# A change to a kernel

A Trainium2 kernel in raw Bass. Each change is traced through the code before it is run; then its result is given, and at the end why.

## The inputs

From the reference program:

~~~python
D_MODEL = 1024
BATCH = 1
SEQ = 256
DEPTH = 1
HEAD_DIM = 64
MIX_WIDTH = D_MODEL
A_HEADS = (MIX_WIDTH // 2) // HEAD_DIM
A_KV_HEADS = 2
B_HEADS = (MIX_WIDTH - A_HEADS * HEAD_DIM) // HEAD_DIM
B_KV_HEADS = 2
A_W = A_HEADS * HEAD_DIM
A_KV_W = A_KV_HEADS * HEAD_DIM
B_W = B_HEADS * HEAD_DIM
B_KV_W = B_KV_HEADS * HEAD_DIM
IN_WIDTH = A_W + 2 * A_KV_W + B_W + 2 * B_KV_W
Q_BLOCK = 128
WINDOW = 128
GRID_W = 64
ROPE_THETA = 10000.0
REL_BUCKETS = 32
REL_MAX_DIST = 128
N_GROUPS = 4
EXPERTS_PER_GROUP = 8
TOP_K = 2
D_EXPERT = D_MODEL // 2
EPS = 1e-6
NEG_INF = -1e30
kernel_name = "hymba_axial_window_hmoe_encoder"
_drawn_inputs = setup_inputs
def setup_inputs(seed: int = 0) -> dict:
    key = jax.random.key(seed)
    ks = jax.random.split(key, 20)
    L, D, F = DEPTH, D_MODEL, D_EXPERT
    G, E = N_GROUPS, EXPERTS_PER_GROUP
    nrm = lambda k, shape, scale: jax.random.normal(k, shape, jnp.float32) * scale
    return {
        "x": nrm(ks[0], (BATCH, SEQ, D), 1.0),
        "norm1_g": 1.0 + nrm(ks[1], (L, D), 0.02),
        "w_in": nrm(ks[2], (L, D, IN_WIDTH), D ** -0.5),
        "qn_g": 1.0 + nrm(ks[3], (L, HEAD_DIM), 0.02),
        "kn_g": 1.0 + nrm(ks[4], (L, HEAD_DIM), 0.02),
        "sink": nrm(ks[5], (L, B_HEADS), 0.5),
        "rel_bias": nrm(ks[6], (REL_BUCKETS, B_HEADS), 0.5),
        "gnorm_a": 1.0 + nrm(ks[7], (L, A_W), 0.02),
        "gnorm_b": 1.0 + nrm(ks[8], (L, B_W), 0.02),
        "w_o": nrm(ks[9], (L, MIX_WIDTH, D), MIX_WIDTH ** -0.5),
        "norm2_g": 1.0 + nrm(ks[10], (L, D), 0.02),
        "w_group": nrm(ks[11], (L, D, G), D ** -0.5),
        "b_group": nrm(ks[12], (L, G), 0.01),
        "w_expert": nrm(ks[13], (L, D, G * E), D ** -0.5),
        "b_expert": nrm(ks[14], (L, G * E), 0.01),
        "w_gate": nrm(ks[15], (L, G, E, D, F), D ** -0.5),
        "w_up": nrm(ks[16], (L, G, E, D, F), D ** -0.5),
        "w_down": nrm(ks[17], (L, G, E, F, D), F ** -0.5),
        "final_g": 1.0 + nrm(ks[18], (D,), 0.02),
    }
def setup_inputs(seed=0):
    import zlib
    import numpy as np
    out = dict(_drawn_inputs(seed))
    spreads = {}
    factors = {'kn_g': 4.1,
     'sink': 8.0,
     'gnorm_a': 9.588,
     'gnorm_b': 10.763,
     'b_group': 26.473,
     'b_expert': 34.55,
     'final_g': 8.332,
     'norm2_g': 4.556}
    for name, (base, spread) in spreads.items():
        noise = np.random.default_rng([zlib.crc32(name.encode()), seed]).standard_normal(out[name].shape)
        drawn = base * np.exp(spread * noise) if base else spread * noise
        out[name] = __import__('jax').numpy.asarray(drawn.astype(out[name].dtype))
    for name, factor in factors.items():
        out[name] = (out[name] * factor).astype(out[name].dtype)
    return out
~~~

## The kernel

This version passes the check below. Parts that the changes do not touch are left out, as marked.

~~~python
from contextlib import ExitStack
import numpy as np
import concourse.bass as bass
from concourse import mybir
F32 = mybir.dt.float32
I32 = mybir.dt.int32
BF16 = mybir.dt.bfloat16
ALU = mybir.AluOpType
ACT = mybir.ActivationFunctionType
AX_X = mybir.AxisListType.X
P = 128
D = 1024
S = 256
TT = S // P
HD = 64
KC = D // P
# ... lines 17 to 24 left out
EPS = 1e-6
# ... lines 26 to 31 left out
LAST_PIECES = (((0, 1), 0, D), ((2,), 0, D), ((3,), 0, D // 2), ((3,), D // 2, D))
# ... lines 33 to 38 left out
C_ID, C_UP, C_ONE, C_IOTA = 0, 128, 256, 384
# ... lines 40 to 50 left out
    half = HD // 2
# ... lines 52 to 71 left out
def bcast(ap, axis, n):
    v = ap.unsqueeze(axis)
    shape = list(v.shape)
    shape[axis] = n
    return v.broadcast_to(shape)
# ... lines 77 to 87 left out
def build_encoder(nc, x, x_cols, gain_cols, norm1_g, w_in, qn_g, kn_g, sink, rel_bias, gnorm_a, gnorm_b, w_o, norm2_g,
# ... lines 89 to 98 left out
    with ExitStack() as ctx:
        def sb(name, cols, dt=F32, parts=P):
            return ctx.enter_context(nc.sbuf_tensor(name, [parts, cols], dt))
        def sem(name):
# ... lines 103 to 105 left out
        region_x = sb("region_x", 2048)
        region_q = sb("region_q", 2560)
        cst = sb("cst", C_ALL)
        stat = sb("stat", 212)
        ident = cst[:, C_ID:C_ID + P]
        upper = cst[:, C_UP:C_UP + P]
        ones = cst[:, C_ONE:C_ONE + P]
        iota1 = cst[:, C_IOTA:C_IOTA + CAP]
        order8 = cst[:, C_ORD:C_ORD + 8]
        tie_row = cst[0:EXPERTS, C_TIE:C_TIE + EXPERTS]
# ... lines 116 to 122 stand in the diff
        region_s = slots[SOFTMAX_SLOT][:, 2048:4096]
        early = slots[EARLY_SLOT]
        bias_sb = early[:, 0:3072].rearrange("p (h j) -> p h j", h=8)
        rope_c = early[:, 3072:3328].rearrange("p (a t d) -> p a t d", a=2, t=TT)
        rope_s = early[:, 3328:3584].rearrange("p (a t d) -> p a t d", a=2, t=TT)
        gains = early[:, 3584:3712].rearrange("p (a d) -> p a d", a=2)
        gswap = early[:, 3712:3840].rearrange("p (a d) -> p a d", a=2)
        rope_in = early[:, 3840:4096]
        cos = rope_in[:, 0:TT * HD].rearrange("p (t d) -> p t d", t=TT)
# ... lines 132 to 147 stand in the diff
        silu_sb = region_q[:, 1024:1536]
        pick = region_q[:, 1536:1792].rearrange("p (t s) -> p t s", t=TT)
        pick_w = region_q[:, 1792:2048].rearrange("p (t s) -> p t s", t=TT)
        place_w = [region_q[:, 2048 + 256 * b:2304 + 256 * b] for b in range(2)]
# ... lines 152 to 158 stand in the diff
        line_sb = region_p[0:8, 1024:1536]
        final_out = slots[TAIL_SLOT][:, 0:2048].rearrange("p (t d) -> p t d", t=TT)
        h_sum = slots[TAIL_SLOT][:, 2048:4096].rearrange("p (t d) -> p t d", t=TT)
        probsT = region_s[:].rearrange("p (b k l q) -> p b k l q", b=2, k=TT, l=4)
        h_junk = region_q[:, 0:512].bitcast(BF16)
        final_gb = slots[TAIL_SLOT + 1][:, 0:D]
        gT = sb("gT", 32)
        g2_rows = gT[:, 16:24]
        final_g_cols = gT[:, 24:32]
        router_w = region_q[:, 2048:2048 + KC * 36].rearrange("p (c n) -> p c n", c=KC)
# ... lines 169 to 176 left out
        neg_half = stat[:, 0:16]
        ssx, rstd1, rstd1_8 = stat[:, 16:18], stat[:, 18:20], stat[:, 20:22]
        ssq = [stat[:, 24 + 8 * t:32 + 8 * t] for t in range(TT)]
        rq = [stat[:, 40 + 8 * t:48 + 8 * t] for t in range(TT)]
        ssk = stat[:, 56:60].rearrange("p (t h) -> p t h", t=TT)
        rk = stat[:, 60:64].rearrange("p (t h) -> p t h", t=TT)
        neg_max = stat[:, 64:96].rearrange("p (s l) -> p s l", s=8)
        row_max = stat[:, 96:128].rearrange("p (s l) -> p s l", s=8)
# ... lines 185 to 191 stand in the diff
        at = [0]
        def scratch(n):
# ... lines 194 to 212 left out
        ps = [ctx.enter_context(nc.psum_tensor(f"bank{b}", [P, 512], F32)) for b in range(8)]
        GATE, UP, GD0, GD1, Y0, Y1, Y2, Y3 = range(8)
        COUNTS, PICKS0, RANKS, ORDER = Y0, Y1, Y2, Y3
        consts_in, x_in, small_in, line_stored, bias_in, gain_in = map(sem, ("consts_in", "x_in", "small_in", "line_stored", "bias_in", "gain_in"))
        xT_in = [sem(f"xT_in{k}") for k in range(4)]
        x1_in, onehot_in, router_in, router_w_in = map(sem, ("x1_in", "onehot_in", "router_in", "router_w_in"))
        w_in_in = [sem(f"w_in_in{c}") for c in range(KC)]
        w_o_in = [sem(f"w_o_in{g}") for g in range(2)]
        rope_in_sem, w_qa_in = sem("rope_in"), sem("w_qa_in")
        gate_pieces, up_half, down_pieces, first_pieces_in, second_pieces_in = map(
            sem, ("gate_pieces", "up_half", "down_pieces", "first_pieces_in", "second_pieces_in"))
        gate_refill_in, up_refill_in, down_refill_in = map(sem, ("gate_refill_in", "up_refill_in", "down_refill_in"))
        last_in = [sem(f"last_down_in{c}") for c in range(len(LAST_PIECES))]
        slot_in = [sem(f"slot_in{s}") for s in range(RING)]
        line_ready, line_cut, line_masked = map(sem, ("line_ready", "line_cut", "line_masked"))
# ... lines 228 to 235 stand in the diff
        k_squared, ssk_ready, final_g_turned, final_g_cut = map(sem, ("k_squared", "ssk_ready", "final_g_turned", "final_g_cut"))
        dve_chain, pool_chain = sem("dve_chain"), sem("pool_chain")
        pick_ready, pick_w_ready, gathered, picks_turned, xg_act, xg_dve = map(
            sem, ("pick_ready", "pick_w_ready", "gathered", "picks_turned", "xg_act", "xg_dve"))
        gate_done, up_done, silu_done, act_done, act_turned, hT_ready = map(sem, ("gate_done", "up_done", "silu_done", "act_done", "act_turned", "hT_ready"))
        down_done, y_ready, place_ready, scattered, summed = map(
            sem, ("down_done", "y_ready", "place_ready", "scattered", "summed"))
        ov_turned, ov_nT, ov_free, ov_in, ov_gu, ov_silu, ov_act, ov_act_turned, ov_hT, ov_y, ov_added = map(
            sem, ("ov_turned", "ov_nT", "ov_free", "ov_in", "ov_gu", "ov_silu", "ov_act", "ov_act_turned", "ov_hT", "ov_y", "ov_added"))
        ssf_ready, mean_ready, rstdf_ready, gained_t0, gained_t1, out_ready, act_out, stored = map(
            sem, ("ssf_ready", "mean_ready", "rstdf_ready", "gained_t0", "gained_t1", "out_ready", "act_out", "stored"))
        ordered = sem("ordered")
        ranks_turned, ranks_cut, places_ready, ranks_sorted, sorted_ready, order_ready = map(
            sem, ("ranks_turned", "ranks_cut", "places_ready", "ranks_sorted", "sorted_ready", "order_ready"))
        KV, QB, QA = range(3)
        STEPS = [(g, jg, qt) for g in (1, 0) for qt in range(TT) for jg in range(2)]
        block = ctx.enter_context(nc.Block())
        @block.sync
        def _(sp):
# ... lines 255 to 264 left out
            sp.dma_start(w_o_sb[1], w_o_c[:, 4:8, :]).then_inc(w_o_in[1], 16)
            def load(u, m, a, expert):
                f = fill_at(u, m, a)
                s = fill_slot(f)
                src = (gate_e, up_e, down_e)[m]
                sp.dma_start(slots[s], src[bass.ds(expert, 1)].rearrange("a p n -> (a p) n")).then_inc(slot_in[s], 16)
            def wait_used(f):
                u, m = FILLED_BY[f - RING]
                sp.wait_ge((gate_done, up_done, down_done)[m], (u + 1) * (2 if m == 2 else 1))
            for a in range(2):
# ... lines 275 to 281 stand in the diff
            load(1, 0, 1, 3)
            sp.wait_ge(max_ready, 4)
            sp.wait_ge(roped, 2)
            sp.wait_ge(k_roped, 1)
            sp.dma_start(w_o_sb[0], w_o_c[:, 0:4, :]).then_inc(w_o_in[0], 16)
            sp.wait_ge(projected, 4)
# ... lines 288 to 296 stand in the diff
                return [sp.value_load(expert_at[0:1, e0 + a:e0 + a + 1], min_val=0, max_val=EXPERTS - 1) for a in members]
            def load_piece(u, m, a, k, pieces, arrived=first_pieces_in):
# ... lines 299 to 301 left out
                src = (gate_e, up_e, down_e)[m]
                sp.dma_start(slots[s][:, cols], src[bass.ds(experts[a], 1), :, cols].rearrange("a p n -> (a p) n")).then_inc(
# ... lines 304 to 382 left out
        def _(pool):
            n = [0]
            def link(ins):
                n[0] += 1
                ins.then_inc(pool_chain, 1)
                pool.wait_ge(pool_chain, n[0])
# ... lines 389 to 396 stand in the diff
            pool.wait_ge(ssx_ready, 2)
            link(pool.tensor_scalar(rstd1, ssx, 1.0 / D, EPS, ALU.mult, ALU.add))
            link(pool.tensor_tensor(rstd1, rstd1, neg_half[:, 0:2], ALU.pow))
            pool.tensor_scalar(rstd1_8, rstd1, HD ** -0.5, None, ALU.mult).then_inc(rstd1_ready, 1)
# ... lines 401 to 414 left out
            pool.tensor_tensor(k_tmp, k2, k2, ALU.mult).then_inc(k_squared, 1)
# ... lines 416 to 424 left out
                        last = pool.tensor_tensor(r[:, 2 * hd:2 * hd + 2, a, :], u[:, 2 * hd:2 * hd + 2, 1 - a, :], s[:, :, a, :], ALU.mult)
            link(last)
# ... lines 427 to 442 stand in the diff
                rstd(rstd2[:, t:t + 1], ss2[:, t:t + 1], D, 1, rstd2_ready)
            pool.wait_ge(final_g_cut, 1)
            pool.wait_ge(ssf_ready, 1)
            pool.tensor_tensor(final_out[:, 0, 0:512], h_sum[:, 0, 0:512], final_gb[:, 0:512], ALU.mult).then_inc(gained_t0, 1)
            for t in range(TT):
                pool.wait_ge(mean_ready, t + 1)
                pool.tensor_tensor(rstdf[:, t:t + 1], rstdf[:, t:t + 1], neg_half[:, 0:1], ALU.pow).then_inc(rstdf_ready, 1)
        @block.scalar
        def _(act):
            act.dma_start(gT[:], gain_cols).then_inc(gain_in, 16)
# ... lines 453 to 468 left out
            for t, arrived in enumerate((x_in, x1_in)):
# ... lines 470 to 472 left out
                act.activation(junk, h[:, t, :], ACT.Square, accum_out=ssx[:, t:t + 1]).then_inc(ssx_ready, 1)
            act.wait_ge(rstd1_ready, 1)
            def cut(t, n, bank):
                r1, r8 = rstd1[:, t:t + 1], rstd1_8[:, t:t + 1]
# ... lines 477 to 483 stand in the diff
                    b0, scale = (10, r8) if n == QB else (0, r1)
                    dst = qk[:, t, b0:b0 + 8, :].rearrange("p (j g) d -> p g j d", g=2)
                    last = act.activation(dst, ps[bank][:].rearrange("p (g j d) -> p g j d", g=2, j=4), ACT.Copy, scale=scale)
                last.then_inc(qkv_cut, 1)
            act.wait_ge(qkv_done, 1)
            cut(0, KV, 0)
            cut(1, KV, 1)
            cut(0, QB, 2)
# ... lines 492 to 498 stand in the diff
                for l in range(4):
                    if g:
                        src = probs[:, s % 2, l, :]
                    else:
# ... lines 503 to 546 stand in the diff
                act.wait_ge(h_turned, k + 1)
                act.activation(hTr[:, 4 * b:4 * b + 4, t * P:(t + 1) * P], ps[4 + 2 * t + b][:].rearrange("p (c t) -> p c t", c=4),
                               ACT.Copy).then_inc(hTr_act, 1)
            act.wait_ge(h_added, 8)
            act.wait_ge(ss2_ready, 1)
            act.activation(h_junk, h[:, 1, :], ACT.Square, accum_out=ss2[:, 1:2]).then_inc(ss2_ready, 1)
            act.wait_ge(gexp_asked, 1)
            act.activation(g_exp, g_off, ACT.Exp).then_inc(gexp_ready, 1)
            act.wait_ge(e2_asked, 1)
            act.activation(e2, e2, ACT.Exp).then_inc(e2_ready, 1)
# ... lines 557 to 594 left out
            for k, (t, half) in enumerate(LAST_ORDER):
# ... lines 596 to 598 left out
                act.activation(silu_sb, h_sum[:, t, 512 * half:512 * half + 512], ACT.Square, scale=D ** -0.5,
                               accum_out=ssf[:, 2 * t + half:2 * t + half + 1]).then_inc(ssf_ready, 1)
# ... lines 601 to 607 left out
        def _(dve):
            n = [0]
            def link(ins):
                n[0] += 1
                ins.then_inc(dve_chain, 1)
                dve.wait_ge(dve_chain, n[0])
# ... lines 614 to 626 left out
            def maxima(s):
                g, jg, qt = STEPS[s]
                dve.wait_ge(scored, s + 1)
                if g:
                    if s >= 2:
                        dve.wait_ge(probs_turned, 2 * (s - 1))
                    for l in range(4):
                        head = (l // 2) * 4 + 2 * jg + l % 2
                        keys = bias_sb[:, head, 255::-1] if qt == 0 else bias_sb[:, head, 383:127:-1]
                        last = dve.tensor_tensor_reduce(
                            probs[:, s % 2, l, :], ps[2 * (s % 2) + l // 2][:, (l % 2) * 256:(l % 2) * 256 + 256],
                            keys, 1.0, sink_b[:, head:head + 1], ALU.add, ALU.max, row_max[:, s, l:l + 1])
                    link(last)
                else:
                    dve.tensor_reduce(row_max[:, s, 0:2], ps[2 * (s % 2)][:].rearrange("p (l k) -> p l k", l=2), AX_X, ALU.max)
                    link(dve.tensor_reduce(row_max[:, s, 2:4], ps[2 * (s % 2) + 1][:].rearrange("p (l k) -> p l k", l=2), AX_X, ALU.max))
                dve.tensor_scalar(neg_max[:, s, :], row_max[:, s, :], -1.0, None, ALU.mult).then_inc(max_ready, 1)
                if g:
                    heads = sink_b[:].rearrange("p (a j) -> p a j", a=2)[:, :, 2 * jg:2 * jg + 2]
                    dve.tensor_tensor(sink_arg[:, s, :].rearrange("p (a j) -> p a j", a=2), heads,
                                      row_max[:, s, :].rearrange("p (a j) -> p a j", a=2), ALU.subtract).then_inc(sink_ready, 1)
            def cut_probs(s):
                dve.wait_ge(probs_turned, 2 * s + 1)
# ... lines 650 to 743 stand in the diff
            dve.tensor_copy(hTr[:, 4:8, P:2 * P], ps[7][:].rearrange("p (c t) -> p c t", c=4)).then_inc(hTr_dve, 1)
            dve.wait_ge(rstd2_ready, 2)
# ... lines 746 to 896 left out
            with dve.If(over > 0):
# ... lines 898 to 907 left out
                with dve.Fori(0, EXPERTS) as e:
                    for t in range(TT):
# ... lines 910 to 915 left out
                        for half in range(2):
                            part = h_sum[:, t, 512 * half:512 * half + 512]
# ... lines 918 to 931 left out
        def _(pe):
# ... lines 933 to 935 left out
            def turn(dst, srcs, done):
                for k, src in enumerate(srcs):
                    last = pe.transpose(dst[:, k * P:k * P + src.shape[0]], src, ident[0:src.shape[0], 0:src.shape[0]])
                last.then_inc(done, 1)
            def qkv(t, n, c, bank):
                if n == KV:
                    cols = w_in_sb[:, c, 512:1536].rearrange("p (g w) -> p g w", w=256)[:, 0::3, :]
                else:
                    cols = w_in_sb[:, c, 768:1280] if n == QB else w_in_sb[:, c, 0:512]
                return pe.matmul(ps[bank][:], xT[:, c, t * P:(t + 1) * P], cols, start=(c == 0), stop=(c == KC - 1))
# ... lines 946 to 954 left out
            last.then_inc(qkv_done, 1)
            for c in range(KC):
                last = qkv(1, QB, c, 3)
# ... lines 958 to 964 stand in the diff
                return qk[:, t, 2 * b:2 * b + 2, :].rearrange("p a d -> p (a d)")
            def scores(s):
                g, jg, qt = STEPS[s]
                if s == 0:
                    pe.wait_ge(qkT_ready, 2)
                if s == 1:
                    pe.wait_ge(qkv_cut, 4)
                if s == 2:
                    pe.wait_ge(qkT_ready, 4)
                if s >= 2:
                    pe.wait_ge(max_ready if STEPS[s - 2][0] else probs_ready, s - 1)
                for j in range(2):
                    for half in range(2):
                        rows = slice(64 * half, 64 * half + 64)
                        last = pe.matmul(ps[2 * (s % 2) + half][:, 256 * j:256 * j + 256],
                                         qkT[rows, 5 * g + 2 * jg + j, qt * P:(qt + 1) * P],
# ... lines 981 to 987 stand in the diff
                    for l in range(4):
                        last = pe.transpose(ps[4 + kt][:, l * P:(l + 1) * P], probs[:, s % 2, l, kt * P:(kt + 1) * P], ident)
                    last.then_inc(probs_turned, 1)
            def weigh_v(s):
                g, jg, qt = STEPS[s]
# ... lines 993 to 1012 stand in the diff
            turn(ps[4], [pair_cols(0, b) for b in range(5, 9)], qk_turned)
            turn(ps[5], [pair_cols(t, 9) for t in range(TT)], qk_turned)
            pe.wait_ge(w_qa_in, 16)
# ... lines 1016 to 1073 stand in the diff
                turn(ps[4 + 2 * t + b], [h[:, t, c * P:(c + 1) * P] for c in range(4 * b, 4 * b + 4)], h_turned)
            def router_logits(t, chunks):
# ... lines 1076 to 1084 left out
            pe.wait_ge(router_ready, 1)
# ... lines 1086 to 1251 left out
            def last_products(k):
                pe.wait_ge(last_in[k], 16 * 4)
                chunks, lo, hi = LAST_PIECES[k]
# ... lines 1255 to 1319 left out
def kernel(**inputs):
# ... lines 1321 to 1323 left out
    from concourse.bass_utils import run_bass_kernel_spmd as _run
    nc = _bacc.Bacc("TRN2", target_bir_lowering=False, num_devices=1, dynamic_dma_scratch_size=1024)
# ... lines 1326 to 1334 stand in the diff
        a = _np.ascontiguousarray(value)
        arrays[f"in_{name}_dram"] = a
# ... lines 1337 to 1341 left out
~~~

## The check

Each version is built for the chip and then run in the instruction-level simulator with its race detector on. The run must end, and the outputs must be finite and agree with the reference within bounds. A version can fail by a data race, a semaphore race, a deadlock, NaN or inf, wrong values, a read of memory that it has not written, or a refusal by the build. The simulator fills memory that was never written with NaN and refuses most reads of bytes that still belong to an earlier tile. The race detector takes semaphore waits and drains, with what follows from them, as order. Queue order serves between TensorE's matmuls and transposes, except in the row-tile case below; on another engine it does not order a compute instruction's write after an earlier compute instruction's read, whatever the distance. It also counts as data races, when nothing orders them, two engines on one PSUM bank and 32-partition quadrant, reads included; two matmuls from different row tiles of one tiling mode into one bank and quadrant; and two Pool instructions in which different Q7 cores both read or both write the same 16 partitions, the cores being counted from each operand's start partition. A wait on an engine's compute instruction covers its earlier compute instructions. Most reads of SBUF or PSUM bytes last written under another tensor's name are refused, padding included.

## Change 1, to the kernel above

~~~diff
--- before.py
+++ after.py
@@ -116,7 +116,7 @@
         tie_col = cst[0:EXPERTS, C_TIE_COL:C_TIE_COL + 1]
         expert_col = cst[0:EXPERTS, C_E_COL:C_E_COL + 1]
         slots = [ring[:, s * SLOT:(s + 1) * SLOT] for s in range(RING)]
-        W_IN_SLOT, W_O1_SLOT, SOFTMAX_SLOT, EARLY_SLOT, QKT_SLOT, TAIL_SLOT = 5, 8, 9, 10, 11, 4
+        W_IN_SLOT, W_O1_SLOT, SOFTMAX_SLOT, EARLY_SLOT, QKT_SLOT, MIX_SLOT, TAIL_SLOT = 5, 8, 9, 10, 11, 4, 4
         w_in_sb = ring[:, W_IN_SLOT * SLOT:(W_IN_SLOT + 3) * SLOT].rearrange("p (c n) -> p c n", c=KC)
         w_o_sb = [slots[s].rearrange("p (c n) -> p c n", c=4) for s in (EARLY_SLOT, W_O1_SLOT)]
         region_p = slots[SOFTMAX_SLOT][:, 0:2048]
@@ -132,16 +132,15 @@
         sin = rope_in[:, TT * HD:2 * TT * HD].rearrange("p (t d) -> p t d", t=TT)
         late = slots[QKT_SLOT]
         junk = region_s[:, 0:D]
-        q_tmp = late[:, 3080:3592].rearrange("p (h d) -> p h d", h=8)
-        k_tmp = late[:, 3592:3848].rearrange("p (t h d) -> p t h d", t=TT, h=2)
-        o_junk = late[:, 3592:3848].bitcast(BF16)
+        q_tmp = late[:, 3072:3584].rearrange("p (h d) -> p h d", h=8)
+        k_tmp = late[:, 3584:3840].rearrange("p (t h d) -> p t h d", t=TT, h=2)
         xT = region_x[:].rearrange("p (c t) -> p c t", c=KC)
-        o_sb = region_x[:].rearrange("p (t d) -> p t d", t=TT)
         hTr = region_x[:].rearrange("p (c t) -> p c t", c=KC)
         xgT = region_x[:, 0:1024].rearrange("p (c s) -> p c s", c=KC)
         y_slots = region_x[:, 1024:2048]
         qk = region_q[:].rearrange("p (t b d) -> p t b d", t=TT, b=20)
-        mixT = region_q[:, 0:2048].rearrange("p (g t c k) -> p g t c k", g=2, t=TT, c=4)
+        mixT = slots[MIX_SLOT][:, 0:2048].rearrange("p (g t c k) -> p g t c k", g=2, t=TT, c=4)
+        o_sq = [slots[MIX_SLOT][:, 2048 + 512 * b:2560 + 512 * b] for b in range(2)]
         hT = region_q[:, 0:512].rearrange("p (c s) -> p c s", c=FC)
         act_sb = region_q[:, 512:1024]
         act_c = act_sb.rearrange("p (k c) -> p c k", c=FC)
@@ -152,7 +151,7 @@
         qkT = late[:, 0:2560].rearrange("p (b t) -> p b t", b=10)
         h_cols = h.rearrange("p t (c k) -> p t c k", c=KC)
         h_rows = h.rearrange("p t (c k) -> p t k c", c=KC)
-        v_sb = late[:, 2560:3080].rearrange("p (t h d) -> p t h d", t=TT, h=4)
+        v_sb = late[:, 2560:3072].rearrange("p (t h d) -> p t h d", t=TT, h=4)
         probs = region_p[:].rearrange("p (b l k) -> p b l k", b=2, l=4)
         onehot_sb = region_p[0:BUCKETS, 0:512]
         relb_sb = region_p[0:BUCKETS, 512:520]
@@ -185,7 +184,7 @@
         sink_arg = stat[:, 128:144].rearrange("p (s l) -> p s l", s=4)
         sink_exp = stat[:, 144:160].rearrange("p (s l) -> p s l", s=4)
         denom = stat[:, 160:192].rearrange("p (s l) -> p s l", s=8)
-        sso = stat[:, 192:196].rearrange("p (g t) -> p g t", g=2)
+        sso = stat[:, 192:196]
         ro = stat[:, 196:200].rearrange("p (g t) -> p g t", g=2)
         ss2, rstd2 = stat[:, 200:202], stat[:, 202:204]
         ssf, rstdf = stat[:, 204:208], stat[:, 208:210]
@@ -228,8 +227,10 @@
         xT_ready, ssx_ready, rstd1_ready = map(sem, ("xT_ready", "ssx_ready", "rstd1_ready"))
         qkv_done, qkv_cut, rope_tables, squared, ssq_ready, rq_ready, roped, k_roped = map(sem, ("qkv_done", "qkv_cut", "rope_tables", "squared", "ssq_ready", "rq_ready", "roped", "k_roped"))
         qk_turned, qkT_ready, scored, max_ready, sink_ready, probs_ready, sink_done = map(sem, ("qk_turned", "qkT_ready", "scored", "max_ready", "sink_ready", "probs_ready", "sink_done"))
-        probs_turned, probsT_dve, probsT_act, weighted_v, o_ready = map(sem, ("probs_turned", "probsT_dve", "probsT_act", "weighted_v", "o_ready"))
-        sso_ready, ro_ready, mix_turned, mixT_ready, projected, h_added = map(sem, ("sso_ready", "ro_ready", "mix_turned", "mixT_ready", "projected", "h_added"))
+        recip_ready, scaled_dve, scaled_act = map(sem, ("recip_ready", "scaled_dve", "scaled_act"))
+        probs_turned, probsT_dve, probsT_act, weighted_v, o_squared = map(sem, ("probs_turned", "probsT_dve", "probsT_act", "weighted_v", "o_squared"))
+        sq_added, sso_ready, sso_read, ro_ready, mixT_ready, projected, h_added = map(
+            sem, ("sq_added", "sso_ready", "sso_read", "ro_ready", "mixT_ready", "projected", "h_added"))
         ss2_ready, rstd2_ready, xg_first, h_turned, hTr_act, hTr_dve, routed, gexp_ready, e2_ready, router_ready = map(
             sem, ("ss2_ready", "rstd2_ready", "xg_first", "h_turned", "hTr_act", "hTr_dve", "routed", "gexp_ready", "e2_ready", "router_ready"))
         gexp_asked, e2_asked, chosen_ready, ranked, counted, flag_ready = map(sem, ("gexp_asked", "e2_asked", "chosen_ready", "ranked", "counted", "flag_ready"))
@@ -275,7 +276,6 @@
                 load(0, 0, a, a)
             for a in range(2):
                 load(0, 1, a, a)
-            load(0, 2, 0, 0)
             sp.wait_ge(qkv_done, 4)
             load(0, 2, 1, 1)
             load(1, 0, 0, 2)
@@ -288,9 +288,9 @@
             load(1, 1, 0, 2)
             sp.wait_ge(weighted_v, 8)
             load(1, 1, 1, 3)
-            sp.wait_ge(sso_ready, 4)
             load(1, 2, 1, 3)
             sp.wait_ge(projected, 8)
+            load(0, 2, 0, 0)
             load(1, 2, 0, 2)
             def order_of(u, members):
                 e0 = first_place(u)
@@ -389,8 +389,7 @@
             def rstd(dst, src, width, cols, ready):
                 link(pool.tensor_scalar(dst, src, 1.0 / width, EPS, ALU.mult, ALU.add))
                 pool.tensor_tensor(dst, dst, neg_half[:, 0:cols], ALU.pow).then_inc(ready, 1)
-            pool.memset(neg_half, -0.5)
-            link(pool.memset(v_sb[:, :, :, 64], 1.0))
+            link(pool.memset(neg_half, -0.5))
             pool.wait_ge(line_cut, 1)
             pool.memset(line_sb[:, 0:2 * P - 1 - WINDOW], NEG)
             pool.memset(line_sb[:, 2 * P + WINDOW:4 * P], NEG).then_inc(line_masked, 1)
@@ -427,16 +426,48 @@
             link(pool.tensor_tensor(k2, k2, bcast(rope_c[:, 1], 2, 2), ALU.mult))
             link(pool.tensor_tensor(k2, k2, k_tmp, ALU.add))
             pool.tensor_tensor(k2, k2, bcast(rk, 3, HD), ALU.mult).then_inc(k_roped, 1)
-            for t in range(TT):
+            def square_q(t):
                 pool.wait_ge(qkv_cut, 5 + t)
-                if t:
-                    pool.wait_ge(roped, t)
                 pool.tensor_tensor(q_tmp, qk[:, t, 0:8, :], qk[:, t, 0:8, :], ALU.mult).then_inc(squared, 1)
+            def turn_pairs(t):
                 pool.wait_ge(ssq_ready, t + 1)
                 rstd(rq[t], ssq[t], HD, 8, rq_ready)
-            for k, (g, t) in enumerate(((1, 0), (1, 1), (0, 0), (0, 1))):
-                pool.wait_ge(sso_ready, k + 1)
-                rstd(ro[:, g, t:t + 1], sso[:, g, t:t + 1], D // 2, 1, ro_ready)
+                u = qk[:, t, 0:8, :].rearrange("p h (b u d) -> p h b u d", b=2, u=2)
+                r = q_tmp.rearrange("p h (b u d) -> p h b u d", b=2, u=2)
+                s_ = rope_s[:, 0, t].rearrange("p (b u d) -> p b u d", b=2, u=2)
+                for a in range(2):
+                    last = pool.tensor_tensor(r[:, :, :, a, :], u[:, :, :, 1 - a, :], bcast(s_[:, :, a, :], 1, 8), ALU.mult)
+                link(last)
+            def rotate(t):
+                qt_ = qk[:, t, 0:8, :]
+                link(pool.tensor_tensor(qt_, qt_, bcast(rope_c[:, 0, t], 1, 8), ALU.mult))
+                link(pool.tensor_tensor(qt_, qt_, q_tmp, ALU.add))
+                pool.wait_ge(rq_ready, t + 1)
+                pool.tensor_tensor(qt_, qt_, bcast(rq[t], 2, HD), ALU.mult).then_inc(roped, 1)
+            def add_squares(k):
+                sq = o_sq[k % 2]
+                pool.wait_ge(o_squared, 2 * k + 2)
+                link(pool.tensor_tensor(sq[:, 0:256], sq[:, 0:256], sq[:, 256:512], ALU.add))
+                pool.tensor_tensor(sq[:, 0:P], sq[:, 0:P], sq[:, P:2 * P], ALU.add).then_inc(sq_added, 1)
+            def root_o(k):
+                g, t = ((1, 0), (1, 1), (0, 0), (0, 1))[k]
+                pool.wait_ge(sso_read, k + 1)
+                rstd(ro[:, g, t:t + 1], sso[:, k:k + 1], D // 2, 1, ro_ready)
+            square_q(0)
+            turn_pairs(0)
+            rotate(0)
+            pool.wait_ge(roped, 1)
+            square_q(1)
+            add_squares(0)
+            turn_pairs(1)
+            root_o(0)
+            rotate(1)
+            add_squares(1)
+            root_o(1)
+            add_squares(2)
+            root_o(2)
+            add_squares(3)
+            root_o(3)
             pool.wait_ge(scored, 8)
             for t in range(TT):
                 pool.wait_ge(ss2_ready, t + 1)
@@ -477,7 +508,7 @@
                 if n == KV:
                     both = ps[bank][:].rearrange("p (g w h d) -> p w g h d", g=2, w=2, h=2)
                     keys = qk[:, t].rearrange("p (g b) d -> p g b d", g=2)[:, :, 8:10, :]
-                    vals = v_sb[:, t].rearrange("p (g h) d -> p g h d", g=2)[:, :, :, 0:64]
+                    vals = v_sb[:, t].rearrange("p (g h) d -> p g h d", g=2)
                     act.activation(keys, both[:, 0], ACT.Copy, scale=r1)
                     last = act.activation(vals, both[:, 1], ACT.Copy, scale=r1)
                 else:
@@ -492,7 +523,7 @@
             act.wait_ge(qkv_done, 2)
             cut(1, QB, 3)
             act.wait_ge(qk_turned, 3)
-            act.activation(qkT[:, 5:9, P:2 * P], ps[6][:].rearrange("p (b t) -> p b t", b=4), ACT.Copy).then_inc(qkT_ready, 1)
+            act.activation(qkT[:, 5:9, P:2 * P], ps[4][:].rearrange("p (b t) -> p b t", b=4), ACT.Copy).then_inc(qkT_ready, 1)
             def exps(s):
                 g, jg, qt = STEPS[s]
                 act.wait_ge(max_ready, s + 1)
@@ -503,44 +534,56 @@
                         src = ps[2 * (s % 2) + l // 2][:, (l % 2) * 256:(l % 2) * 256 + 256]
                         if l == 0:
                             act.wait_ge(probs_turned, 2 * (s - 1))
-                    last = act.activation(probs[:, s % 2, l, :], src, ACT.Exp, bias=neg_max[:, s, l:l + 1])
+                    last = act.activation(probs[:, s % 2, l, :], src, ACT.Exp, bias=neg_max[:, s, l:l + 1],
+                                          accum_out=denom[:, s, l:l + 1])
                 last.then_inc(probs_ready, 1)
                 if g:
                     act.wait_ge(sink_ready, s + 1)
                     act.activation(sink_exp[:, s, :], sink_arg[:, s, :], ACT.Exp).then_inc(sink_done, 1)
+            def scale_probs(s):
+                act.wait_ge(recip_ready, s + 1)
+                act.wait_ge(probs_ready, s + 1)
+                for l in (2, 3):
+                    last = act.activation(probs[:, s % 2, l, :], probs[:, s % 2, l, :], ACT.Copy, scale=denom[:, s, l:l + 1])
+                last.then_inc(scaled_act, 1)
             def cut_probs(s):
                 act.wait_ge(probs_turned, 2 * s + 2)
                 if s >= 2:
                     act.wait_ge(weighted_v, s - 1)
                 act.activation(probsT[:, s % 2, 1], ps[5][:].rearrange("p (l q) -> p l q", l=4), ACT.Copy).then_inc(probsT_act, 1)
-            def square_o(g, t, k):
-                act.wait_ge(o_ready, k)
-                w = o_sb[:, t, 512 * g:512 * g + 512]
-                if (g, t) != (1, 0):
-                    act.wait_ge(sso_ready, 2 * (1 - g) + t)
-                act.activation(o_junk, w, ACT.Square, accum_out=sso[:, g, t:t + 1]).then_inc(sso_ready, 1)
-            for s in range(8):
+            def square_o(s):
+                act.wait_ge(mixT_ready, s + 1)
+                if s >= 4:
+                    act.wait_ge(sso_ready, s // 2 - 1)
+                act.activation(o_sq[s // 2 % 2][:, 256 * (s % 2):256 * (s % 2) + 256], ps[6][:, 0:256],
+                               ACT.Square).then_inc(o_squared, 1)
+            def read_sum(k, bank):
+                act.wait_ge(sso_ready, k + 1)
+                act.activation(sso[:, k:k + 1], ps[bank][:, 0:1], ACT.Copy).then_inc(sso_read, 1)
+            exps(0)
+            scale_probs(0)
+            act.wait_ge(qkv_done, 3)
+            cut(0, QA, 6)
+            for s in range(1, 8):
+                if s >= 3:
+                    square_o(s - 3)
                 exps(s)
-                if s >= 1:
-                    cut_probs(s - 1)
-                if s == 0:
-                    act.wait_ge(qkv_done, 3)
-                    cut(0, QA, 7)
-                if s == 2:
+                cut_probs(s - 1)
+                scale_probs(s)
+                if s == 3:
                     act.wait_ge(qkv_done, 4)
                     cut(1, QA, 7)
-                if s == 3:
-                    square_o(1, 0, 2)
+                if s in (4, 6):
+                    read_sum(s // 2 - 2, 2)
                 if s == 4:
                     act.dma_start(router_w[:, :, 0:4], w_group[0].rearrange("(p c) n -> p c n", p=P)).then_inc(router_w_in, 16)
                     act.dma_start(router_w[:, :, 4:36], w_expert[0].rearrange("(p c) n -> p c n", p=P)).then_inc(router_w_in, 16)
-                if s == 5:
-                    square_o(1, 1, 4)
-                if s == 7:
-                    square_o(0, 0, 6)
+            square_o(5)
             cut_probs(7)
-            square_o(0, 1, 8)
-            act.wait_ge(sso_ready, 4)
+            square_o(6)
+            read_sum(2, 0)
+            square_o(7)
+            read_sum(3, 6)
             act.wait_ge(h_added, 6)
             act.activation(h_junk, h[:, 0, :], ACT.Square, accum_out=ss2[:, 0:1]).then_inc(ss2_ready, 1)
             for k, (t, b) in enumerate(((0, 0), (0, 1), (1, 0))):
@@ -650,94 +693,83 @@
                 if s >= 2:
                     dve.wait_ge(weighted_v, s - 1)
                 dve.tensor_copy(probsT[:, s % 2, 0], ps[4][:].rearrange("p (l q) -> p l q", l=4)).then_inc(probsT_dve, 1)
-            def outputs(s):
+            def scale_probs(s):
+                g, jg, qt = STEPS[s]
+                dve.wait_ge(probs_ready, s + 1)
+                if g:
+                    dve.wait_ge(sink_done, s + 1)
+                    link(dve.tensor_tensor(denom[:, s, :], denom[:, s, :], sink_exp[:, s, :], ALU.add))
+                dve.reciprocal(denom[:, s, :], denom[:, s, :]).then_inc(recip_ready, 1)
+                dve.wait_ge(recip_ready, s + 1)
+                part = probs[:, s % 2, 0:2, :]
+                dve.tensor_tensor(part, part, bcast(denom[:, s, 0:2], 2, S), ALU.mult).then_inc(scaled_dve, 1)
+            def mix_out(s):
                 g, jg, qt = STEPS[s]
                 dve.wait_ge(weighted_v, s + 1)
-                pv = ps[6][:, 0:260].rearrange("p (l d) -> p l d", l=4)
-                if g:
-                    dve.wait_ge(sink_done, s + 1)
-                    link(dve.tensor_tensor(denom[:, s, :], pv[:, :, 64], sink_exp[:, s, :], ALU.add))
-                    link(dve.reciprocal(denom[:, s, :], denom[:, s, :]))
-                else:
-                    link(dve.reciprocal(denom[:, s, :], pv[:, :, 64]))
-                for a in range(2):
-                    dst = o_sb[:, qt, 512 * g + 256 * a + 128 * jg:512 * g + 256 * a + 128 * jg + 128]
-                    last = dve.tensor_tensor(dst.rearrange("p (j d) -> p j d", j=2), pv[:, 2 * a:2 * a + 2, 0:64],
-                                             bcast(denom[:, s, 2 * a:2 * a + 2], 2, HD), ALU.mult)
-                last.then_inc(o_ready, 1)
-            def mix_out(g, t, k, bank=7):
-                dve.wait_ge(mix_turned, k)
-                dve.tensor_tensor(mixT[:, 1 - g, t], ps[bank][:].rearrange("p (c t) -> p c t", c=4),
-                                  bcast(gT[:, 8 + 4 * g:12 + 4 * g], 2, P), ALU.mult).then_inc(mixT_ready, 1)
+                dve.tensor_tensor(mixT[:, 1 - g, qt, 2 * jg:2 * jg + 2, :], ps[6][:, 0:256].rearrange("p (c t) -> p c t", c=2),
+                                  bcast(gT[:, 8 + 4 * g + 2 * jg:10 + 4 * g + 2 * jg], 2, P), ALU.mult).then_inc(mixT_ready, 1)
             def add_projection(g, t, half, k, bank):
                 dve.wait_ge(projected, k)
+                dve.wait_ge(ro_ready, 2 * (1 - g) + t + 1)
                 if g == 0:
                     dve.wait_ge(h_added, 4)
                 part = h[:, t, 512 * half:512 * half + 512]
                 dve.scalar_tensor_tensor(part, ps[bank][:], ro[:, g, t:t + 1], part, ALU.mult, ALU.add).then_inc(h_added, 1)
-            def turn_out(k, t):
-                dve.wait_ge(qk_turned, k)
-                dve.tensor_copy(qkT[:, 0:4, t * P:(t + 1) * P], ps[7][:].rearrange("p (b t) -> p b t", b=4)).then_inc(qkT_ready, 1)
-            def rotate(t):
+            def turn_out(t, pair):
+                dve.wait_ge(qk_turned, 5 + 2 * t + pair)
+                dve.tensor_copy(qkT[:, 2 * pair:2 * pair + 2, t * P:(t + 1) * P],
+                                ps[6][:, 256:512].rearrange("p (b t) -> p b t", b=2)).then_inc(qkT_ready, 1)
+            def sum_squares(t):
                 dve.wait_ge(squared, t + 1)
                 dve.tensor_reduce(ssq[t], q_tmp, AX_X, ALU.add).then_inc(ssq_ready, 1)
-                dve.wait_ge(ssq_ready, t + 1)
-                dve.wait_ge(rope_tables, 1)
-                qt_ = qk[:, t, 0:8, :]
-                u = qt_.rearrange("p h (b u d) -> p h b u d", b=2, u=2)
-                r = q_tmp.rearrange("p h (b u d) -> p h b u d", b=2, u=2)
-                s_ = rope_s[:, 0, t].rearrange("p (b u d) -> p b u d", b=2, u=2)
-                for a in range(2):
-                    last = dve.tensor_tensor(r[:, :, :, a, :], u[:, :, :, 1 - a, :], bcast(s_[:, :, a, :], 1, 8), ALU.mult)
-                link(last)
-                link(dve.tensor_tensor(qt_, qt_, bcast(rope_c[:, 0, t], 1, 8), ALU.mult))
-                link(dve.tensor_tensor(qt_, qt_, q_tmp, ALU.add))
-                dve.wait_ge(rq_ready, t + 1)
-                dve.tensor_tensor(qt_, qt_, bcast(rq[t], 2, HD), ALU.mult).then_inc(roped, 1)
-            for s in range(8):
-                if s not in (3, 4):
-                    maxima(s)
-                if s >= 1:
-                    cut_probs(s - 1)
-                if s == 0:
-                    dve.wait_ge(qk_turned, 4)
-                    dve.tensor_copy(qkT[:, 4, :], ps[5][:, 256:512]).then_inc(qkT_ready, 1)
-                if s == 2:
-                    maxima(3)
-                    dve.wait_ge(qkv_done, 4)
-                if s >= 2:
-                    outputs(s - 2)
-                if s == 1:
-                    rotate(0)
-                if s == 2:
-                    turn_out(5, 0)
-                if s == 3:
-                    maxima(4)
-                    mix_out(1, 0, 1)
-                    rotate(1)
-                if s == 4:
-                    dve.wait_ge(ro_ready, 1)
-                    add_projection(1, 0, 0, 1, 7)
-                    turn_out(6, 1)
-                if s == 5:
-                    add_projection(1, 0, 1, 2, 7)
-                if s == 6:
-                    mix_out(1, 1, 2)
-                if s == 7:
-                    dve.wait_ge(ro_ready, 2)
-                    add_projection(1, 1, 0, 3, 7)
-                    dve.wait_ge(router_w_in, 32)
-                    dve.tensor_tensor(router_w, router_w, bcast(g2_rows, 2, 36), ALU.mult).then_inc(router_ready, 1)
+            maxima(0)
+            dve.wait_ge(qk_turned, 4)
+            dve.tensor_copy(qkT[:, 4, :], ps[5][:, 256:512]).then_inc(qkT_ready, 1)
+            maxima(1)
+            scale_probs(0)
+            cut_probs(0)
+            maxima(2)
+            sum_squares(0)
+            scale_probs(1)
+            cut_probs(1)
+            maxima(3)
+            scale_probs(2)
+            mix_out(0)
+            cut_probs(2)
+            turn_out(0, 0)
+            scale_probs(3)
+            maxima(4)
+            mix_out(1)
+            cut_probs(3)
+            turn_out(0, 1)
+            sum_squares(1)
+            scale_probs(4)
+            add_projection(1, 0, 0, 1, 7)
+            maxima(5)
+            mix_out(2)
+            cut_probs(4)
+            scale_probs(5)
+            turn_out(1, 0)
+            add_projection(1, 0, 1, 2, 7)
+            maxima(6)
+            mix_out(3)
+            cut_probs(5)
+            turn_out(1, 1)
+            scale_probs(6)
+            add_projection(1, 1, 0, 3, 7)
+            maxima(7)
+            mix_out(4)
+            cut_probs(6)
+            scale_probs(7)
+            add_projection(1, 1, 1, 4, 7)
+            dve.wait_ge(router_w_in, 32)
+            dve.tensor_tensor(router_w, router_w, bcast(g2_rows, 2, 36), ALU.mult).then_inc(router_ready, 1)
+            mix_out(5)
             cut_probs(7)
-            outputs(6)
-            mix_out(0, 0, 3, 0)
-            add_projection(1, 1, 1, 4, 7)
-            outputs(7)
-            dve.wait_ge(ro_ready, 3)
+            mix_out(6)
             add_projection(0, 0, 0, 5, 1)
-            mix_out(0, 1, 4, 4)
+            mix_out(7)
             add_projection(0, 0, 1, 6, 2)
-            dve.wait_ge(ro_ready, 4)
             add_projection(0, 1, 0, 7, 3)
             add_projection(0, 1, 1, 8, 0)
             dve.wait_ge(h_turned, 4)
@@ -958,7 +990,7 @@
             last.then_inc(qkv_done, 1)
             def global_q(t, chunks):
                 for c in chunks:
-                    last = qkv(t, QA, c, 7)
+                    last = qkv(t, QA, c, 6 + t)
                 if c == KC - 1:
                     last.then_inc(qkv_done, 1)
             def pair_cols(t, b):
@@ -981,7 +1013,8 @@
                                          qkT[rows, 5 * g + 4, :], start=True, stop=True)
                 last.then_inc(scored, 1)
             def turn_probs(s):
-                pe.wait_ge(probs_ready, s + 1)
+                pe.wait_ge(scaled_dve, s + 1)
+                pe.wait_ge(scaled_act, s + 1)
                 for kt in range(TT):
                     if s >= 1:
                         pe.wait_ge((probsT_dve, probsT_act)[kt], s)
@@ -993,20 +1026,31 @@
                 pe.wait_ge(probsT_dve, s + 1)
                 pe.wait_ge(probsT_act, s + 1)
                 if s >= 1:
-                    pe.wait_ge(o_ready, s)
-                for l in range(4):
-                    for kt in range(TT):
-                        last = pe.matmul(ps[6][:, 65 * l:65 * l + 65], probsT[:, s % 2, kt, l, :],
-                                         v_sb[:, kt, 2 * g + l // 2, :], start=(kt == 0), stop=(kt == TT - 1))
+                    pe.wait_ge(mixT_ready, s)
+                    pe.wait_ge(o_squared, s)
+                for kt in range(TT):
+                    for kv in range(2):
+                        last = pe.matmul(ps[6][64 * kv:64 * kv + 64, 0:256], v_sb[:, kt, 2 * g + kv, :],
+                                         probsT[:, s % 2, kt, 2 * kv:2 * kv + 2, :].rearrange("p l q -> p (l q)"),
+                                         start=(kt == 0), stop=(kt == TT - 1))
                 last.then_inc(weighted_v, 1)
-            def turn_mix(g, t, bank):
-                pe.wait_ge(o_ready, 4 * (1 - g) + 2 * t + 2)
-                turn(ps[bank], [o_sb[:, t, 512 * g + c * P:512 * g + (c + 1) * P] for c in range(4)], mix_turned)
-            def project(g, t, half, bank):
-                for c in range(4 * g, 4 * g + 4):
-                    last = pe.matmul(ps[bank][:], mixT[:, 1 - g, t, c - 4 * g, :], w_o_sb[g][:, c - 4 * g, 512 * half:512 * half + 512],
-                                     start=(c == 4 * g), stop=(c == 4 * g + 3))
-                last.then_inc(projected, 1)
+            def turn_queries(t, pair):
+                pe.wait_ge(roped, t + 1)
+                pe.wait_ge(mixT_ready, 1 + 2 * t + pair)
+                pe.wait_ge(o_squared, 1 + 2 * t + pair)
+                turn(ps[6][:, 256:512], [pair_cols(t, b) for b in (2 * pair, 2 * pair + 1)], qk_turned)
+            def sum_o(k, bank):
+                pe.wait_ge(sq_added, k + 1)
+                pe.matmul(ps[bank][:, 0:1], o_sq[k % 2][:, 0:P], ones[:, 0:1], start=True, stop=True).then_inc(sso_ready, 1)
+            def project(g, t, half, bank, chunks=range(4)):
+                if half == 0 and 0 in chunks:
+                    pe.wait_ge(w_o_in[g], 16)
+                    pe.wait_ge(mixT_ready, 4 * (1 - g) + 2 * t + 2)
+                for c in chunks:
+                    last = pe.matmul(ps[bank][:], mixT[:, 1 - g, t, c, :], w_o_sb[g][:, c, 512 * half:512 * half + 512],
+                                     start=(c == 0), stop=(c == 3))
+                if 3 in chunks:
+                    last.then_inc(projected, 1)
                 return last
             pe.wait_ge(consts_in, 16)
             pe.wait_ge(qkv_cut, 3)
@@ -1016,58 +1060,66 @@
             global_q(0, range(0, 4))
             scores(0)
             scores(1)
-            turn(ps[6], [pair_cols(1, b) for b in range(5, 9)], qk_turned)
+            turn(ps[4], [pair_cols(1, b) for b in range(5, 9)], qk_turned)
             pe.wait_ge(k_roped, 1)
             turn(ps[5][:, 256:512], [pair_cols(t, 4) for t in range(TT)], qk_turned)
             global_q(0, range(4, 8))
+            global_q(1, range(0, 1))
             pe.wait_ge(qkT_ready, 4)
-            for s in range(8):
-                turn_probs(s)
-                if s == 2:
-                    pe.wait_ge(roped, 1)
-                    pe.wait_ge(qkv_cut, 6)
-                    turn(ps[7], [pair_cols(0, b) for b in range(0, 4)], qk_turned)
-                if s == 3:
-                    turn_mix(1, 0, 7)
-                if s == 4:
-                    pe.wait_ge(roped, 2)
-                    pe.wait_ge(h_added, 1)
-                    turn(ps[7], [pair_cols(1, b) for b in range(0, 4)], qk_turned)
-                if s >= 1:
-                    weigh_v(s - 1)
-                if s == 2:
-                    pe.wait_ge(qkT_ready, 5)
-                if s == 4:
-                    pe.wait_ge(qkT_ready, 6)
-                if s + 2 < 8:
-                    scores(s + 2)
-                if s == 0:
-                    pe.wait_ge(qkv_cut, 5)
-                    global_q(1, range(0, 4))
-                if s == 1:
-                    global_q(1, range(4, 8))
-                if s == 3:
-                    pe.wait_ge(mixT_ready, 1)
-                    pe.wait_ge(w_o_in[1], 16)
-                    project(1, 0, 0, 7)
-                if s == 4:
-                    project(1, 0, 1, 7)
-                if s == 5:
-                    pe.wait_ge(h_added, 2)
-                    turn_mix(1, 1, 7)
-                if s == 6:
-                    pe.wait_ge(mixT_ready, 2)
-                    project(1, 1, 0, 7)
-            turn_mix(0, 0, 0)
+            turn_probs(0)
+            scores(2)
+            global_q(1, range(1, 4))
+            turn_probs(1)
+            scores(3)
+            global_q(1, range(4, 6))
+            weigh_v(0)
+            turn_probs(2)
+            turn_queries(0, 0)
+            global_q(1, range(6, 8))
+            pe.wait_ge(qkT_ready, 5)
+            scores(4)
+            weigh_v(1)
+            turn_probs(3)
+            turn_queries(0, 1)
+            pe.wait_ge(qkv_cut, 6)
+            project(1, 0, 0, 7, range(0, 2))
+            sum_o(0, 2)
+            project(1, 0, 0, 7, range(2, 4))
+            pe.wait_ge(qkT_ready, 6)
+            pe.wait_ge(sso_read, 1)
+            scores(5)
+            weigh_v(2)
+            turn_probs(4)
+            pe.wait_ge(h_added, 1)
+            project(1, 0, 1, 7, range(0, 2))
+            turn_queries(1, 0)
+            project(1, 0, 1, 7, range(2, 4))
+            pe.wait_ge(qkT_ready, 7)
+            scores(6)
+            weigh_v(3)
+            turn_probs(5)
+            turn_queries(1, 1)
+            pe.wait_ge(h_added, 2)
+            project(1, 1, 0, 7, range(0, 2))
+            sum_o(1, 2)
+            project(1, 1, 0, 7, range(2, 4))
+            pe.wait_ge(qkT_ready, 8)
+            pe.wait_ge(sso_read, 2)
+            scores(7)
+            weigh_v(4)
+            turn_probs(6)
             pe.wait_ge(h_added, 3)
             project(1, 1, 1, 7)
+            weigh_v(5)
+            turn_probs(7)
+            weigh_v(6)
+            project(0, 0, 0, 1)
+            sum_o(2, 0)
             weigh_v(7)
-            pe.wait_ge(w_o_in[0], 16)
-            pe.wait_ge(mixT_ready, 3)
-            project(0, 0, 0, 1)
-            turn_mix(0, 1, 4)
             project(0, 0, 1, 2)
-            pe.wait_ge(mixT_ready, 4)
+            pe.wait_ge(mixT_ready, 8)
+            pe.wait_ge(o_squared, 8)
+            sum_o(3, 6)
             project(0, 1, 0, 3)
             def turn_h(t, b):
                 pe.wait_ge(h_added, 5 + 2 * t + b)
@@ -1326,9 +1378,11 @@
     arrays, args = {}, []
     consts, rope, onehot = shape_constants()
     x_cols = inputs["x"][0].reshape(S, KC, P).transpose(2, 1, 0)
-    gain_cols = _np.concatenate([inputs[n][0].reshape(-1, P).T for n in ("norm1_g", "gnorm_a", "gnorm_b")]
+    gain_cols = _np.concatenate([inputs["norm1_g"][0].reshape(-1, P).T]
+                                + [inputs[n][0].reshape(2, 4, HD).swapaxes(0, 1).reshape(4, P).T for n in ("gnorm_a", "gnorm_b")]
                                 + [inputs["norm2_g"][0].reshape(P, KC), inputs["final_g"].reshape(-1, P).T], 1)
     by_rows = {n: inputs[n].reshape(1, -1, P, KC).swapaxes(2, 3).reshape(1, -1, D) for n in ("x", "w_o")}
+    by_rows["w_o"] = by_rows["w_o"].reshape(2, 2, 4, HD, D).swapaxes(1, 2).reshape(1, 2 * 4 * 2 * HD, D)
     every = [("x", by_rows["x"]), ("x_cols", x_cols), ("gain_cols", gain_cols)]
     every += [(n, by_rows.get(n, inputs[n])) for n in _INS[1:]] + [("consts", consts), ("rope", rope), ("onehot", onehot)]
     for name, value in every:
~~~

### Trace

1. Hunks in order.
- MIX_SLOT = 4 is added, shared with TAIL_SLOT.
- q_tmp and k_tmp shift by 8 columns; o_junk and o_sb go; mixT moves to slot 4 columns 0:2048; o_sq takes 2048:3072.
- v_sb loses its ones column.
- sso becomes flat.
- New semaphores: recip_ready, scaled_dve, scaled_act, o_squared, sq_added, sso_read.
- SP: load(0,2,0,0) moves behind `projected` 8; the `sso_ready` 4 wait goes.
- Pool takes the q rotation and the adding of squares (add_squares), and keeps the ro roots.
- ACT: bank 4 for the turned pairs, accum_out into denom, scaling of l = 2,3, square_o, read_sum.
- DVE: scaling of l = 0,1, mix_out straight from bank 6, turn_out by pairs.
- PE: global_q(t) in bank 6+t, transposed weigh_v, turn_queries, sum_o, a split project.
- Host: w_o rows and the gnorm columns are permuted.

2. Layout. scores puts half (= kv) in bank 2*(s%2)+half and j at 256*j, so l = 2*kv + j. weigh_v writes partitions 64*kv..+63 from `v_sb[:, kt, 2 * g + kv, :]` and probsT l = 2kv..2kv+1, giving [64, 256] as (j, q). mix_out stores chunk c = 2*jg+j, so row 64*kv+d of chunk c is head 4*kv+c. The host takes w_o as (2,2,4,64,D) with axes 1,2 swapped, that is (group, c, kv, d), and the gains as (kv, c, d) to (c, kv, d). These agree. Column reordering of w_o happened earlier and touches another axis.

3. Softmax. exps leaves the row sum in denom[:, s, l]; for g=1 sink_exp is added after `sink_done`, then the reciprocal. Queries lie on partitions at that point, so per-partition scaling is right. DVE waits `probs_ready` s+1 and its own `recip_ready`; ACT waits both too. The two scale disjoint l. turn_probs waits `scaled_dve` and `scaled_act`. The next writer of that probs buffer waits `probs_turned` 2*(s-1), which is turn_probs(s-2). For s=4: 6, both turns of s=2. Ordered.

4. Do weigh_v's four matmuls spoil each other's written bits? Order: kt0/kv0 start, kt0/kv1 start, kt1/kv0, kt1/kv1. The Trainium skill's PSUM page says a first matmul clears the bank only over the 32-partition quadrants it writes. kv0 holds quadrants 0-1 and kv1 quadrants 2-3, so both sums survive. turn_queries uses the same bank across all quadrants, but only between finished weigh_v groups. K is 128 throughout, so no row tiles differ here.

5. Bank 6 between engines. global_q(0) fills it and cut(0,QA,6) reads it. weigh_v(0) waits `probsT_act` 1, which ACT issues after that cut, so the cut is covered. mix_out(s) follows `weighted_v`; square_o(s) follows `mixT_ready` s+1, so DVE and ACT do not read together. weigh_v(s) waits both counts at s. turn_queries(0,0) waits 1 and 1, (0,1) 2 and 2, (1,0) 3 and 3, (1,1) 4 and 4. turn_out's read ends before `qkT_ready` 5, 6, 7, 8, awaited ahead of weigh_v(1), (2), (3), (4). Those counts also give scores(4..7) exactly the pair each reads.

6. Banks 4 and 5. The second turn into ps[4] comes after scores(0), which waits `qkT_ready` 2; the first copies, in left-out lines, are presumably those two increments. turn_probs(0) sits behind `qkT_ready` 4, so ACT's bank-4 copy and DVE's bank-5 copy are finished.

7. Borrowed columns for sum_o. sum_o(0,2) follows turn_probs(3), hence maxima(3); scores(5) waits `sso_read` 1. sum_o(1,2) follows turn_probs(5); scores(7) waits `sso_read` 2. sum_o(2,0) is read by read_sum(2,0); could the projection into bank 0 for (0,1,1) arrive first? PE waits `o_squared` 8, and square_o(7) stands after read_sum(2,0) on ACT, so that read is covered. sum_o(3,6) is followed in bank 6 by turn_h(1,0), behind `h_added` 7, which needs `ro_ready` 4 and so `sso_read` 4. That is covered too.

8. Bank 7: project(1,0,0) waits `qkv_cut` 6; the next three wait `h_added` 1, 2, 3. The splits leave the group open while work goes only to banks 2 and 6.

9. o_sq buffers: pair k uses k%2. square_o(4) waits `sso_ready` 1 and square_o(6) waits 2, the sums that last read those buffers. Pool links the two adds and waits `o_squared` 2k+2. The matmul against ones gives a per-token sum on partitions; root_o divides by 512 and its (g,t) order matches `2 * (1 - g) + t + 1`.

10. Pool rotation. q_tmp: square, DVE reduce, then the overwrite behind `ssq_ready`; square_q(1) waits `roped` 1. Writes to qk are linked. All operands are SBUF at partition 0, legal for GpSimd, with at most three free dimensions. The dropped `rope_tables` wait is a question: the k rotation on Pool already reads these tables and is linked, so any earlier Pool write, or a wait made for k, covers them; the exact producer is left out.

11. Slot reuse. Is slot 4 free early? The old code loaded it at that point, so nothing live sat there. The new load waits `projected` 8, after every project and sum_o(3). load(1,2,1,3), by the visible order slot 11, waits `weighted_v` 8: qkT and v_sb are read by then, and q_tmp finished with `roped` 2, which turn_queries awaited. qk, no longer overwritten by mixT, is covered by h_junk only after `h_added` 6, past every turn. router_w covers B pairs of t=1, turned before ACT's `qk_turned` 3.

12. Deadlock run. First trip: maxima(0), exps(0), DVE copy after `qk_turned` 4, maxima(1), scale(0) on both, turn_probs(0), scores(2). No cycle. Middle: PE at turn_queries(0,1) needs mix_out(1) and square_o(1); ACT reaches square_o(1) after cut(1,QA), which needs `qkv_done` 4, issued earlier. add_projection 1 needs root_o(0), behind turn_pairs(1), behind sum_squares(1), which DVE issues first; read_sum(0) needs scale(4), also issued before that add. `roped` 2 follows root_o(0) and PE asks for it only at turn_queries(1,0). At s=6, `sso_read` 2 follows ACT scale(6), whose reciprocal DVE issues before add_projection 3. Last: weigh_v(7) needs `o_squared` 7, with `sso_ready` 2 long reached; mix_out(7) waits behind add_projection 5, which needs `sso_read` 3 from sum_o(2), issued before weigh_v(7). All drains.

13. SP: `projected` 4 needs only w_o_in[1]; w_o_sb[0] loads after `roped` 2 and `max_ready` 4, the last readers of the early slot. No cycle there.

14. Weighing: no fault found. Unseen remain earlier uses of bank 6 before global_q(0) and the rope table producer. The riskiest new access is sum_o's column in bank 0, closed by `pe.wait_ge(o_squared, 8)`. The forecast is a pass.

Verdict before the run: it passes the check (chance of passing: 84 in 100).

### Result

The version passed the check.

## Why change 1 passed

A near version was refused by the build:

~~~text
ValueError: I-855 (InstTensorScalarPtr): ins[0], tensor 'bank2', is in PSUM, which the Pool engine (nc.gpsimd) cannot read or write, and the compiler refuses it. Issue this instruction on nc.vector or nc.scalar, or give it a tensor in SBUF
  line 1388, in kernel: build_encoder(nc, *args, out)
  line 381, in build_encoder: @block.gpsimd
  line 465, in _: root_o(0, 2)
  line 455, in root_o: pool.tensor_scalar(r, ps[bank][:, 0:1], 2.0 / D, EPS, ALU.mult, ALU.add).then_inc(sso_read, 1)
~~~

From that version to this one (the hunks that bear on the fault; one other is left out):

~~~diff
--- before.py
+++ after.py
@@ -185,4 +185,5 @@
         sink_exp = stat[:, 144:160].rearrange("p (s l) -> p s l", s=4)
         denom = stat[:, 160:192].rearrange("p (s l) -> p s l", s=8)
+        sso = stat[:, 192:196]
         ro = stat[:, 196:200].rearrange("p (g t) -> p g t", g=2)
         ss2, rstd2 = stat[:, 200:202], stat[:, 202:204]
@@ -449,11 +450,8 @@
                 link(pool.tensor_tensor(sq[:, 0:256], sq[:, 0:256], sq[:, 256:512], ALU.add))
                 pool.tensor_tensor(sq[:, 0:P], sq[:, 0:P], sq[:, P:2 * P], ALU.add).then_inc(sq_added, 1)
-            def root_o(k, bank):
+            def root_o(k):
                 g, t = ((1, 0), (1, 1), (0, 0), (0, 1))[k]
-                r = ro[:, g, t:t + 1]
-                pool.wait_ge(sso_ready, k + 1)
-                pool.tensor_scalar(r, ps[bank][:, 0:1], 2.0 / D, EPS, ALU.mult, ALU.add).then_inc(sso_read, 1)
                 pool.wait_ge(sso_read, k + 1)
-                pool.tensor_tensor(r, r, neg_half[:, 0:1], ALU.pow).then_inc(ro_ready, 1)
+                rstd(ro[:, g, t:t + 1], sso[:, k:k + 1], D // 2, 1, ro_ready)
             square_q(0)
             turn_pairs(0)
@@ -463,12 +461,12 @@
             add_squares(0)
             turn_pairs(1)
-            root_o(0, 2)
+            root_o(0)
             rotate(1)
             add_squares(1)
-            root_o(1, 2)
+            root_o(1)
             add_squares(2)
-            root_o(2, 0)
+            root_o(2)
             add_squares(3)
-            root_o(3, 6)
+            root_o(3)
             pool.wait_ge(scored, 8)
             for t in range(TT):
@@ -555,9 +553,12 @@
                 act.activation(probsT[:, s % 2, 1], ps[5][:].rearrange("p (l q) -> p l q", l=4), ACT.Copy).then_inc(probsT_act, 1)
             def square_o(s):
-                act.wait_ge(weighted_v, s + 1)
+                act.wait_ge(mixT_ready, s + 1)
                 if s >= 4:
                     act.wait_ge(sso_ready, s // 2 - 1)
                 act.activation(o_sq[s // 2 % 2][:, 256 * (s % 2):256 * (s % 2) + 256], ps[6][:, 0:256],
                                ACT.Square).then_inc(o_squared, 1)
+            def read_sum(k, bank):
+                act.wait_ge(sso_ready, k + 1)
+                act.activation(sso[:, k:k + 1], ps[bank][:, 0:1], ACT.Copy).then_inc(sso_read, 1)
             exps(0)
             scale_probs(0)
@@ -573,4 +574,6 @@
                     act.wait_ge(qkv_done, 4)
                     cut(1, QA, 7)
+                if s in (4, 6):
+                    read_sum(s // 2 - 2, 2)
                 if s == 4:
                     act.dma_start(router_w[:, :, 0:4], w_group[0].rearrange("(p c) n -> p c n", p=P)).then_inc(router_w_in, 16)
@@ -579,5 +582,7 @@
             cut_probs(7)
             square_o(6)
+            read_sum(2, 0)
             square_o(7)
+            read_sum(3, 6)
             act.wait_ge(h_added, 6)
             act.activation(h_junk, h[:, 0, :], ACT.Square, accum_out=ss2[:, 0:1]).then_inc(ss2_ready, 1)
~~~

The easiest place to break is the hand-off of the square sums from PSUM to Pool. `sum_o` leaves them in column 0 of bank 2 (twice), bank 0 and bank 6, while the root is taken on Pool. ScalarE makes the crossing in `read_sum`: `act.activation(sso[:, k:k + 1], ps[bank][:, 0:1], ACT.Copy).then_inc(sso_read, 1)`. Pool then waits `sso_read` k+1 and works on `sso`, an SBUF slice of `stat`.

The near version let `root_o` read `ps[bank][:, 0:1]` with `pool.tensor_scalar`. The build refused it at `root_o(0, 2)`, naming `bank2` as ins[0] and stating that Pool cannot read or write PSUM. The deciding rule is in that message and in the Trainium skill's PSUM page, which gives GpSimd no access to PSUM.

The added copy needs its own order, and has it. `sso_ready` k+1 precedes each read. `pe.wait_ge(sso_read, 1)` and `pe.wait_ge(sso_read, 2)` stand before `scores(5)` and `scores(7)`, which refill bank 2. For bank 0, `read_sum(2, 0)` stands before `square_o(7)` on ScalarE, and PE waits `o_squared` 8. For bank 6, `turn_h(1,0)` waits `h_added` 7, behind `ro_ready` 4 and so `sso_read` 4. The refusal gave no program, so the near version's other differences were not run.

On a chip. No chip run of this version is shown, and a pass in the simulator leaves that open.

The trace in hindsight. The forecast was right. Step 7 carried most of it: it follows each borrowed column from `sum_o` through `read_sum` to the bank's next writer. Steps 5 and 12 close bank 6 and the wait cycles. One gap remains: step 10 checks Pool's operands for the rotation only, and step 9 treats `root_o` without asking which memory it reads, the very point the near version failed on. Step 6 ("presumably"), step 10's table producer, and step 11's slots 4 and 11 rested on left-out lines or a guess. The pass settles those doubts, and step 14's about earlier uses of bank 6, for this check in the simulator only.

To carry over. When a reduction moves to TensorE and its follow-up arithmetic runs on Pool, check that every Pool operand is in SBUF, and that the engine copying the sum out of PSUM is awaited before the borrowed bank is written again.
